# A change to a kernel

A Trainium2 kernel in Tile for eight cores. Each change is traced through the code before it is run; then its result is given, and at the end why.

## The inputs

From the reference program:

~~~python
D_MODEL = 1024
BATCH = 1
SEQ = 256
DEPTH = 2
N_A_LAYERS = DEPTH // 2
N_B_LAYERS = DEPTH - N_A_LAYERS
GDN_HEADS = 8
GDN_HEAD_DIM = D_MODEL // GDN_HEADS
GDN_WIDTH = GDN_HEADS * GDN_HEAD_DIM
CONV_K = 4
GDN_CHUNK = 64
A_IN_COLS = 4 * GDN_WIDTH + 2 * GDN_HEADS
MOBA_HEADS = 8
MOBA_HEAD_DIM = D_MODEL // MOBA_HEADS
MOBA_WIDTH = MOBA_HEADS * MOBA_HEAD_DIM
MOBA_BLOCK = 256
MOBA_TOP_K = 3
MOBA_Q_CHUNK = 32
DEEPNORM_ALPHA = (2 * DEPTH) ** 0.25
DEEPNORM_BETA = (8 * DEPTH) ** -0.25
LN_EPS = 1e-5
RMS_EPS = 1e-6
kernel_name = "yoco_gated_deltanet_moba_deepnorm"
_drawn_inputs = setup_float32
def setup_float32(seed: int = 0) -> dict:
    key = jax.random.key(0)
    ks = jax.random.split(key, 16)
    nrm = jax.random.normal
    f32 = jnp.float32
    x = nrm(ks[0], (BATCH, SEQ, D_MODEL), f32)
    a_w_in = nrm(ks[1], (N_A_LAYERS, D_MODEL, A_IN_COLS), f32) * D_MODEL ** -0.5
    a_conv_w = nrm(ks[2], (N_A_LAYERS, CONV_K, 3 * GDN_WIDTH), f32) * CONV_K ** -0.5
    a_A_log = jnp.log(jax.random.uniform(ks[3], (N_A_LAYERS, GDN_HEADS), f32, 1.0, 16.0))
    dt = jnp.exp(jax.random.uniform(ks[4], (N_A_LAYERS, GDN_HEADS), f32,
                                    math.log(1e-3), math.log(1e-1)))
    a_dt_bias = jnp.log(jnp.expm1(dt))
    a_norm_w = 1.0 + 0.02 * nrm(ks[5], (N_A_LAYERS, GDN_HEAD_DIM), f32)
    a_w_out = nrm(ks[6], (N_A_LAYERS, GDN_WIDTH, D_MODEL), f32) * GDN_WIDTH ** -0.5 * DEEPNORM_BETA
    a_ln_g = 1.0 + 0.02 * nrm(ks[7], (N_A_LAYERS, D_MODEL), f32)
    a_ln_b = 0.02 * nrm(ks[8], (N_A_LAYERS, D_MODEL), f32)
    b_w_kv = nrm(ks[9], (D_MODEL, 2 * MOBA_WIDTH), f32) * D_MODEL ** -0.5
    b_w_in = nrm(ks[10], (N_B_LAYERS, D_MODEL, 2 * MOBA_WIDTH), f32) * D_MODEL ** -0.5
    b_w_out = nrm(ks[11], (N_B_LAYERS, MOBA_WIDTH, D_MODEL), f32) * MOBA_WIDTH ** -0.5 * DEEPNORM_BETA
    b_ln_g = 1.0 + 0.02 * nrm(ks[12], (N_B_LAYERS, D_MODEL), f32)
    b_ln_b = 0.02 * nrm(ks[13], (N_B_LAYERS, D_MODEL), f32)
    return {"x": x, "a_w_in": a_w_in, "a_conv_w": a_conv_w, "a_A_log": a_A_log,
            "a_dt_bias": a_dt_bias, "a_norm_w": a_norm_w, "a_w_out": a_w_out,
            "a_ln_g": a_ln_g, "a_ln_b": a_ln_b, "b_w_kv": b_w_kv, "b_w_in": b_w_in,
            "b_w_out": b_w_out, "b_ln_g": b_ln_g, "b_ln_b": b_ln_b}
def setup_float32(seed=0):
    import zlib
    import numpy as np
    out = dict(_drawn_inputs(seed))
    spreads = {}
    factors = {'a_norm_w': 8.0, 'a_ln_g': 2.864, 'a_ln_b': 2.924, 'b_ln_g': 2.884, 'b_ln_b': 2.747}
    for name, (base, spread) in spreads.items():
        noise = np.random.default_rng([zlib.crc32(name.encode()), seed]).standard_normal(out[name].shape)
        drawn = base * np.exp(spread * noise) if base else spread * noise
        out[name] = __import__('jax').numpy.asarray(drawn.astype(out[name].dtype))
    for name, factor in factors.items():
        out[name] = (out[name] * factor).astype(out[name].dtype)
    return out
def setup_inputs():
    return {k: jnp.asarray(v).astype(jnp.bfloat16) for k, v in setup_float32(0).items()}
~~~

## The kernel

This version passes the check below.

~~~python
import numpy as np
import ml_dtypes
from concourse import mybir
import concourse.bass as bass
BF = mybir.dt.bfloat16
F32 = mybir.dt.float32
ACT = mybir.ActivationFunctionType
OP = mybir.AluOpType
AX = mybir.AxisListType
ET = mybir.EngineType
GROUPS = [list(range(8))]
ALPHA = float((2 * 2) ** 0.25)
SC = float(128 ** -0.5)
def input_shard_spec():
    return {}
def _consts():
    i = np.arange(128)
    I, J = i[:, None], i[None, :]
    low = I > J
    m2 = -1.0 * (low & (I // 2 == J // 2))
    m8 = -1.0 * (low & (I // 8 == J // 8) & (I // 2 != J // 2))
    m32 = -1.0 * (low & (I // 32 == J // 32) & (I // 8 != J // 8))
    m128 = -1.0 * (low & (I // 32 != J // 32))
    up = 1.0 * (J >= I)
    cneg = -1e30 * (J > I)
    b16 = np.concatenate([m2, m8, m32, m128, up, cneg], axis=1).astype(ml_dtypes.bfloat16)
    blk = ((1.0 / 1024) * (I % 32 == J % 32)).astype(np.float32)
    return b16, blk
def kernel(tc, ins, outs):
    nc = tc.nc
    out = outs[0]
    b16_np, blk_np = _consts()
    cb_d = nc.inline_tensor(b16_np, name="cb16")
    blk_d = nc.inline_tensor(blk_np, name="cblk")
    from contextlib import ExitStack
    with ExitStack() as st:
        sb = st.enter_context(tc.sbuf_pool(name="sb", bufs=1))
        ps = st.enter_context(tc.psum_pool(name="ps", bufs=1))
        st.enter_context(tc.manual_schedule(engines={ET.PE, ET.Activation, ET.DVE, ET.Pool, ET.SP}))
        def T(shape, dt, name):
            return sb.tile(shape, dt, name=name)
        def B(k, shape, name, dt=F32):
            return ps.tile(shape, dt, name=name, tag=f"b{k}", bufs=1)
        V, S, G, P, Y = nc.vector, nc.scalar, nc.gpsimd, nc.tensor, nc.sync
        x_sb = T([128, 4, 2, 256], BF, "x_sb")
        xv = ins["x"][0].rearrange("(a p) (q c) -> p q a c", p=128, c=256)
        Y.dma_start(out=x_sb[:, 0], in_=xv[:, 0])
        S.dma_start(out=x_sb[:, 1], in_=xv[:, 1])
        Y.dma_start(out=x_sb[:, 2], in_=xv[:, 2])
        S.dma_start(out=x_sb[:, 3], in_=xv[:, 3])
        dum = T([128, 512], BF, "dum")
        V.memset(dum[:], 0.0)
        pid = Y.partition_id()
        pidv = V.partition_id()
        WA = T([128, 4, 8, 128], BF, "WA")
        wav = ins["a_w_in"][0].rearrange("(a p) c -> p a c", p=128)
        a_off = [1024, 2048, 0, 3072]
        wab = T([128, 8, 16], BF, "wab")
        S.dma_start(out=wab[:], in_=ins["a_w_in"][0, :, 4096:4112].rearrange("(a p) c -> p a c", p=128))
        al = T([128, 2, 8], BF, "al")
        Y.dma_start(out=WA[:, 0, 0:4], in_=wav[:, 0:4, bass.ds(pid * 128 + a_off[0], 128)])
        cwr = T([4, 3, 128], BF, "cwr")
        cwv = ins["a_conv_w"][0].rearrange("j (s r) -> j s r", s=3)
        Y.dma_start(out=cwr[:], in_=cwv[:, :, bass.ds(pid * 128, 128)])
        Y.dma_start(out=WA[:, 0, 4:8], in_=wav[:, 4:8, bass.ds(pid * 128 + a_off[0], 128)])
        cb = T([128, 6, 128], BF, "cb")
        Y.dma_start(out=cb[:], in_=cb_d[:, :].rearrange("p (a c) -> p a c", c=128))
        M2, M8, M32, M128, UP, CNEG = (cb[:, k, :] for k in range(6))
        for s in (1, 2, 3):
            Y.dma_start(out=WA[:, s], in_=wav[:, :, bass.ds(pid * 128 + a_off[s], 128)])
        BLKt = T([128, 128], F32, "BLKt")
        Y.dma_start(out=BLKt[:], in_=blk_d[:, :])
        BLK = BLKt[:]
        nwr = T([1, 128], BF, "nwr")
        Y.dma_start(out=nwr[:], in_=ins["a_norm_w"][0:1, :])
        xres = T([128, 256], BF, "xres")
        Y.dma_start(out=xres[:], in_=ins["x"][0, bass.ds(pid * 32, 32), :].rearrange("t (j f) -> j t f", f=256))
        rows = T([128, 4, 256], BF, "rows")
        def load_rows(r, nm):
            Y.dma_start(out=rows[:, r, :], in_=ins[nm][0:1, :].rearrange("o (j f) -> j o f", f=256).to_broadcast([4, 32, 256]))
        WO1 = T([128, 8, 1024], BF, "WO1")
        wo1v = ins["a_w_out"][0].rearrange("(a p) c -> p a c", p=128)
        for a in range(4):
            Y.dma_start(out=WO1[:, 2 * a:2 * a + 2], in_=wo1v[:, 2 * a:2 * a + 2])
        WB = T([128, 4, 8, 128], BF, "WB")
        kvv = ins["b_w_kv"].rearrange("(a p) c -> p a c", p=128)
        qzv = ins["b_w_in"][0].rearrange("(a p) c -> p a c", p=128)
        Y.dma_start(out=WB[:, 0], in_=kvv[:, :, bass.ds(pid * 128, 128)])
        Y.dma_start(out=WB[:, 1], in_=qzv[:, :, bass.ds(pid * 128, 128)])
        Y.dma_start(out=WB[:, 2], in_=qzv[:, :, bass.ds(pid * 128 + 1024, 128)])
        Y.dma_start(out=WB[:, 3], in_=kvv[:, :, bass.ds(pid * 128 + 1024, 128)])
        load_rows(0, "a_ln_g")
        load_rows(1, "a_ln_b")
        WO2 = T([128, 8, 1024], BF, "WO2")
        wo2v = ins["b_w_out"][0].rearrange("(a p) c -> p a c", p=128)
        IDN = T([128, 128], BF, "IDN")
        G.memset(IDN[:], 0.0)
        G.affine_select(out=IDN[:], in_=IDN[:], compare_op=OP.not_equal, fill=1.0, base=0, pattern=[[-1, 128]], channel_multiplier=1)
        G.dma_start(out=al[:, 0, :], in_=ins["a_A_log"][0:1, :].partition_broadcast(128))
        G.dma_start(out=al[:, 1, :], in_=ins["a_dt_bias"][0:1, :].partition_broadcast(128))
        TRI = T([128, 128], F32, "TRI")
        G.memset(TRI[:], 1.0)
        G.affine_select(out=TRI[:], in_=TRI[:], compare_op=OP.is_ge, fill=0.0, base=0, pattern=[[1, 128]], channel_multiplier=-1)
        cst = T([128, 8], F32, "cst")
        V.memset(cst[:, 0:1], float(np.e))
        V.memset(cst[:, 1:2], 4e-6)
        V.memset(cst[:, 2:3], 0.0)
        V.memset(cst[:, 4:6], -0.5)
        V.memset(cst[:, 6:8], 0.5)
        ep = T([1, 2], F32, "ep")
        V.memset(ep[:, 0:1], 0.0)
        V.memset(ep[:, 1:2], 1e-5 / (ALPHA * ALPHA))
        onef = T([128, 128], F32, "onef")
        V.memset(onef[:], 1.0)
        ones = T([128, 1], BF, "ones")
        V.memset(ones[:], 1.0)
        onesq = T([128, 128], BF, "onesq")
        V.memset(onesq[:], 1.0)
        pre = T([128, 3, 260], BF, "pre")
        V.memset(pre[:, :, 0:4], 0.0)
        scr = T([128, 1], F32, "scr")
        S.activation(scr[:], cst[:, 2:3], ACT.Softplus)
        nw = [0]
        def warm(n, bk, cols=512):
            nw[0] += 1
            w = B(bk, [128, 512], f"wm{nw[0]}")
            for _ in range(n):
                P.matmul(w[:, 0:cols], dum[:, 0:128], dum[:, 0:cols], start=True, stop=True)
        def mm(o, *pairs):
            for n, (a, b) in enumerate(pairs):
                P.matmul(o, a[:], b[:], start=(n == 0), stop=(n == len(pairs) - 1))
        warm(4, 7)
        warm(1, 7, 128)
        xT = T([128, 8, 256], BF, "xT")
        for q in range(4):
            if q < 3:
                pt = B(q, [128, 2, 256], f"pt{q}", BF)
                pts = [pt[:, 0, :], pt[:, 1, :]]
            else:
                pts = [B(3 + c, [128, 256], f"pt3{c}", BF)[:] for c in range(2)]
            for c in range(2):
                for t in range(2):
                    P.transpose(pts[c][:, 128 * t:128 * t + 128], x_sb[:, q, t, 128 * c:128 * c + 128], IDN[:])
            if q < 3:
                V.tensor_copy(xT[:, 2 * q:2 * q + 2, :], pt[:])
            else:
                V.tensor_copy(xT[:, 6, :], pts[0])
                S.copy(xT[:, 7, :], pts[1])
        pg = B(0, [128, 2, 16], "pg")
        for t in range(2):
            for k in range(8):
                P.matmul(pg[:, t, :], xT[:, k, 128 * t:128 * t + 128], wab[:, k, :], start=(k == 0), stop=(k == 7))
        pcw = B(1, [128, 3, 4], "pcw", BF)
        ppk = B(2, [128, 256], "ppk")
        for k in range(4):
            P.matmul(ppk[:], WA[:, 0, k, :], xT[:, k, :], start=(k == 0), stop=False)
        for s in range(3):
            P.transpose(pcw[:, s, :], cwr[:, s, :], IDN[0:4, 0:4])
        for k in range(4, 8):
            P.matmul(ppk[:], WA[:, 0, k, :], xT[:, k, :], start=False, stop=(k == 7))
        alf = T([128, 2], F32, "alf")
        V.tensor_copy(alf[:], al[:, :, bass.ds(pidv, 1)].rearrange("p a o -> p (a o)"))
        ea = T([128, 1], F32, "ea")
        G.tensor_tensor(ea[:], cst[:, 0:1], alf[:, 0:1], OP.pow)
        ga = T([128, 2], F32, "ga")
        V.tensor_scalar(ga[:], pg[:, :, bass.ds(pidv + 8, 1)].rearrange("p a o -> p (a o)"), alf[:, 1:2], None, OP.add)
        gb = T([128, 2], F32, "gb")
        V.tensor_copy(gb[:], pg[:, :, bass.ds(pidv, 1)].rearrange("p a o -> p (a o)"))
        sp = T([128, 2], F32, "sp")
        S.activation(sp[:], ga[:], ACT.Softplus)
        tb = T([128, 2], F32, "tb")
        S.activation(tb[:], gb[:], ACT.Tanh, scale=0.5)
        gg = T([128, 2], F32, "gg")
        V.tensor_scalar(gg[:], sp[:], ea[:], -1.0, OP.mult, OP.mult)
        cw = T([128, 12], F32, "cw")
        cwb = T([128, 12], BF, "cwb")
        V.tensor_copy(cwb[:], pcw[:].rearrange("p s j -> p (s j)"))
        V.tensor_copy(cw[:], pcw[:].rearrange("p s j -> p (s j)"))
        diag = T([128, 3, 4, 128], BF, "diag")
        def mkdiag(s, j0, j1):
            G.tensor_tensor(diag[:, s, j0:j1, :], IDN[:].unsqueeze(1).to_broadcast([128, j1 - j0, 128]),
                            cwb[:, 4 * s + j0:4 * s + j1].unsqueeze(2).to_broadcast([128, j1 - j0, 128]), OP.mult)
        mkdiag(1, 2, 4)
        for j in range(2):
            V.tensor_scalar(diag[:, 1, j, :], IDN[:], cw[:, 4 + j:5 + j], None, OP.mult)
        mkdiag(2, 0, 4)
        mkdiag(0, 0, 4)
        V.tensor_copy(pre[:, 0, 4:260], ppk[:])
        gbc = [gg[:, t:t + 1].to_broadcast([128, 128]) for t in range(2)]
        pgr = [B(7, [128, 128], "pgr0"), B(3, [128, 128], "pgr1")]
        pgc = B(6, [128, 2], "pgc")
        P.matmul(pgc[:, 0:1], TRI[:], gg[:, 0:1], start=True, stop=True)
        P.matmul(pgc[:, 1:2], onef[:], gg[:, 0:1], start=True, stop=False)
        P.matmul(pgc[:, 1:2], TRI[:], gg[:, 1:2], start=False, stop=True)
        P.matmul(pgr[0][:], gbc[0], TRI[:], start=True, stop=True)
        pck = B(2, [128, 256], "pck")
        for j in range(4):
            P.matmul(pck[:], diag[:, 1, j, :], pre[:, 0, 1 + j:257 + j], start=(j == 0), stop=(j == 3))
        P.matmul(pgr[1][:], gbc[0], onef[:], start=True, stop=False)
        P.matmul(pgr[1][:], gbc[1], TRI[:], start=False, stop=True)
        gcc = T([128, 2], F32, "gcc")
        ngc = T([128, 2], F32, "ngc")
        V.tensor_scalar_mul(ngc[:], pgc[:], -1.0)
        V.tensor_copy(gcc[:], pgc[:])
        beta = T([128, 2], F32, "beta")
        V.tensor_scalar(beta[:], tb[:], 0.5, 0.5, OP.mult, OP.add)
        dl = T([128, 2, 128], F32, "dl")
        E = T([128, 2, 128], BF, "E")
        BD10 = T([128, 128], BF, "BD10")
        DT = T([128, 3, 128], BF, "DT")
        thk = T([128, 256], F32, "thk")
        S.activation(dl[:, 0, :], pgr[0][:], ACT.Abs, bias=ngc[:, 0:1])
        S.activation(E[:, 0, :], dl[:, 0, :], ACT.Exp, scale=-1.0)
        S.activation(thk[:], pck[:], ACT.Tanh, scale=0.5)
        S.activation(dl[:, 1, :], pgr[1][:], ACT.Abs, bias=ngc[:, 1:2])
        S.activation(E[:, 1, :], dl[:, 1, :], ACT.Exp, scale=-1.0)
        S.activation(BD10[:], pgr[0][:], ACT.Exp, scale=-1.0, bias=gcc[:, 1:2])
        S.activation(DT[:, 2, :], pgr[1][:], ACT.Exp, bias=ngc[:, 0:1])
        sT = T([128, 2, 256], BF, "sT")
        kT, qT = sT[:, 0, :], sT[:, 1, :]
        EM = T([128, 2, 2, 128], BF, "EM")
        Eb = T([128, 2, 128], BF, "Eb")
        k2 = T([128, 256], BF, "k2")
        V.scalar_tensor_tensor(EM[:, 0, 0, :], E[:, 0, :], beta[:, 0:1], M2, OP.mult, OP.mult)
        V.scalar_tensor_tensor(EM[:, 1, 0, :], E[:, 0, :], beta[:, 0:1], M8, OP.mult, OP.mult)
        V.scalar_tensor_tensor(kT, thk[:], 1.0, pck[:], OP.add, OP.mult)
        V.tensor_tensor(k2[:], kT, kT, OP.mult)
        pss = B(5, [128, 2], "pss")
        pG = [B(4, [128, 2, 128], "pG0"), B(6, [128, 128], "pG1")]
        P.matmul(pss[:, 0:2], onef[0:1, :], cst[0:1, 1:2].to_broadcast([1, 2]), start=True, stop=False)
        ppv = B(0, [128, 256], "ppv")
        for k in range(8):
            P.matmul(ppv[:], WA[:, 1, k, :], xT[:, k, :], start=(k == 0), stop=(k == 7))
        kt = [kT[:, 0:128], kT[:, 128:256]]
        mm(pG[0][:, 0, :], (kt[0], kt[0]))
        for t in range(2):
            P.matmul(pss[:, t:t + 1], k2[:, 128 * t:128 * t + 128], ones[:], start=False, stop=(t == 1))
        mm(pG[1][:], (kt[1], kt[1]))
        mm(pG[0][:, 1, :], (kt[1], kt[0]))
        ppq = B(1, [128, 256], "ppq")
        for k in range(8):
            P.matmul(ppq[:], WA[:, 2, k, :], xT[:, k, :], start=(k == 0), stop=(k == 7))
        rc = T([128, 2], F32, "rc")
        for n, m in enumerate([M2, M8]):
            V.scalar_tensor_tensor(EM[:, n, 1, :], E[:, 1, :], beta[:, 1:2], m, OP.mult, OP.mult)
        V.reciprocal(rc[:], pss[:])
        C2 = [T([128, 128], BF, f"C2_{t}") for t in range(2)]
        C2t = [T([128, 128], BF, f"C2t_{t}") for t in range(2)]
        C8 = [T([128, 128], BF, f"C8_{t}") for t in range(2)]
        Ak = T([128, 2, 128], BF, "Ak")
        for t in range(2):
            G.tensor_scalar(Eb[:, t, :], E[:, t, :], beta[:, t:t + 1], None, OP.mult)
        S.activation(Ak[:, 1, :], pG[1][:], ACT.Copy, scale=rc[:, 1:2])
        V.scalar_tensor_tensor(C2[0][:], pG[0][:, 0, :], rc[:, 0:1], EM[:, 0, 0, :], OP.mult, OP.mult)
        V.transpose(C2t[0][:], C2[0][:])
        V.scalar_tensor_tensor(C8[0][:], pG[0][:, 0, :], rc[:, 0:1], EM[:, 1, 0, :], OP.mult, OP.mult)
        V.tensor_tensor(C2[1][:], Ak[:, 1, :], EM[:, 0, 1, :], OP.mult)
        V.transpose(C2t[1][:], C2[1][:])
        V.tensor_tensor(C8[1][:], Ak[:, 1, :], EM[:, 1, 1, :], OP.mult)
        S.copy(pre[:, 1, 4:260], ppv[:])
        X, Xt = [0, 0], [0, 0]
        for t in range(2):
            X[t], Xt[t] = T([128, 128], BF, f"X2_{t}"), T([128, 128], BF, f"X2t_{t}")
        for t in range(1):
            G.tensor_tensor(X[t][:], C2[t][:], IDN[:], OP.add)
            G.tensor_tensor(Xt[t][:], C2t[t][:], IDN[:], OP.add)
        Cm = T([128, 2, 2, 128], BF, "Cm")
        C10 = T([128, 128], BF, "C10")
        nb1 = T([128, 1], F32, "nb1")
        H = {}
        def f_ak():
            S.activation(Ak[:, 0, :], pG[0][:, 0, :], ACT.Copy, scale=rc[:, 0:1])
            G.tensor_tensor(Ak[:], Ak[:], Eb[:], OP.mult)
            G.tensor_tensor(Cm[:, 0], Ak[:], M32.unsqueeze(1).to_broadcast([128, 2, 128]), OP.mult)
            G.tensor_tensor(rk[:], rc[:], cst[:, 6:8], OP.pow)
            G.tensor_tensor(bvk[:], rk[:], beta[:], OP.mult)
            G.tensor_tensor(Cm[:, 1], Ak[:], M128.unsqueeze(1).to_broadcast([128, 2, 128]), OP.mult)
            G.tensor_tensor(DT[:, 0:2, :], E[:], UP.unsqueeze(1).to_broadcast([128, 2, 128]), OP.mult)
        rk = T([128, 2], F32, "rk")
        bvk = T([128, 2], F32, "bvk")
        def f_vconv():
            H["pcv"] = B(0, [128, 2, 128], "pcv")
            for t in range(2):
                for j in range(4):
                    P.matmul(H["pcv"][:, t, :], pre[:, 1, 1 + j + 128 * t:129 + j + 128 * t], diag[:, 2, j, :], start=(j == 0), stop=(j == 3))
            H["thv"] = T([128, 2, 128], F32, "thv")
            S.activation(H["thv"][:], H["pcv"][:], ACT.Tanh, scale=0.5)
        bv = T([128, 2, 128], BF, "bv")
        def f_v2():
            vs = T([128, 2, 128], F32, "vs")
            V.scalar_tensor_tensor(vs[:], H["thv"][:], 1.0, H["pcv"][:], OP.add, OP.mult)
            for t in range(2):
                G.tensor_scalar(bv[:, t, :], vs[:, t, :], bvk[:, t:t + 1], None, OP.mult)
        def f_qpre():
            S.copy(pre[:, 2, 4:260], ppq[:])
        def f_c10():
            V.tensor_scalar_mul(nb1[:], beta[:, 1:2], -1.0)
            V.tensor_scalar(BD10[:], BD10[:], nb1[:], None, OP.mult)
            V.scalar_tensor_tensor(C10[:], pG[0][:, 1, :], rc[:, 1:2], BD10[:], OP.mult, OP.mult)
        def f_qconv():
            H["pcq"] = B(1, [128, 256], "pcq")
            for j in range(4):
                P.matmul(H["pcq"][:], diag[:, 0, j, :], pre[:, 2, 1 + j:257 + j], start=(j == 0), stop=(j == 3))
            H["thq"] = T([128, 256], F32, "thq")
            S.activation(H["thq"][:], H["pcq"][:], ACT.Tanh, scale=0.5)
        q2 = T([128, 256], BF, "q2")
        def f_q2():
            V.scalar_tensor_tensor(qT, H["thq"][:], 1.0, H["pcq"][:], OP.add, OP.mult)
            S.activation(q2[:], qT, ACT.Square, scale=0.256)
        PT = T([128, 3, 128], BF, "PT")
        def f_pP():
            H["pP"] = B(4, [128, 3, 128], "pP")
            for n, (j, i) in enumerate([(0, 0), (1, 1), (0, 1)]):
                P.matmul(H["pP"][:, n, :], kT[:, 128 * j:128 * j + 128], qT[:, 128 * i:128 * i + 128], start=True, stop=True)
        def f_pt():
            V.tensor_tensor(PT[:], H["pP"][:], DT[:], OP.mult)
        eps2 = T([128, 2], F32, "eps2")
        nwf = T([128, 1], F32, "nwf")
        def f_eps():
            H["pe2"] = pe2 = B(6, [128, 3], "pe2")
            for t in range(2):
                P.matmul(pe2[:, t:t + 1], q2[:, 128 * t:128 * t + 128], ones[:], start=True, stop=True)
            P.matmul(pe2[:, 2:3], nwr[:], ones[0:1, :], start=True, stop=True)
        def f_eps2():
            pe2 = H["pe2"]
            V.tensor_scalar_add(eps2[:], pe2[:, 0:2], 2.62144e-7)
            V.tensor_scalar_mul(nwf[:], pe2[:, 2:3], 0.5 * float(128 ** 0.5) / ALPHA)
        def f_zproj(t):
            def f():
                if t == 0:
                    H["pz"] = B(0, [128, 2, 128], "pz")
                for k in range(8):
                    P.matmul(H["pz"][:, t, :], xT[:, k, 128 * t:128 * t + 128], WA[:, 3, k, :], start=(k == 0), stop=(k == 7))
                if t == 1:
                    H["thz"] = T([128, 2, 128], F32, "thz")
                    S.activation(H["thz"][:], H["pz"][:], ACT.Tanh, scale=0.5)
            return f
        zs = T([128, 2, 128], F32, "zs")
        def f_z2():
            V.scalar_tensor_tensor(zs[:], H["thz"][:], 1.0, H["pz"][:], OP.add, OP.mult)
        plan = {"N0": [f_ak, f_qpre], "Y0": [f_vconv], "X0": [f_qconv, f_c10], "N1": [f_v2], "Y1": [f_zproj(0), f_q2],
                "X1": [f_pP, f_zproj(1)], "N2": [f_pt, f_eps], "Y2": [f_z2], "L0": [f_eps2]}
        def fill(key):
            for f in plan[key]:
                f()
        BV, BS = (2, 5), (3, 7)
        def sbt(name, t):
            return T([128, 128], BF, f"{name}_{t}")
        N, Nt, R, Yy, Yt = [0, 0], [0, 0], [0, 0], [0, 0], [0, 0]
        for lv in range(3):
            for t in range(2):
                C = C8[t][:] if lv == 0 else Cm[:, lv - 1, t, :]
                pv, px = B(BV[t], [128, 128], f"pNt{lv}_{t}"), B(BS[t], [128, 128], f"pN{lv}_{t}")
                if lv == 0:
                    mm(px[:], (IDN, C), (C2t[t], C))
                    mm(pv[:], (C, IDN), (C, C2t[t]))
                else:
                    mm(pv[:], (C, Xt[t]))
                    mm(px[:], (Xt[t], C))
                N[t], Nt[t] = sbt(f"N{lv}", t), sbt(f"Nt{lv}", t)
                V.tensor_copy(Nt[t][:], pv[:])
                S.copy(N[t][:], px[:])
                if lv == 0 and t == 1:
                    V.tensor_tensor(X[t][:], C2[t][:], IDN[:], OP.add)
                    V.tensor_tensor(Xt[t][:], C2t[t][:], IDN[:], OP.add)
            fill(f"N{lv}")
            for t in range(2):
                last = lv == 2 and t == 1
                pv, px = B(BV[t], [128, 128], f"pY{lv}_{t}"), B(BS[t], [128, 3, 128], f"pR{lv}_{t}")
                mm(pv[:], (Nt[t], X[t]))
                mm(px[:, 0, :], (N[t], Nt[t]))
                mm(px[:, 1, :], (IDN, Xt[t]), (X[t], Nt[t]))
                if last:
                    mm(px[:, 2, :], (Nt[t], N[t]))
                RY = T([128, 3, 128], BF, f"RY{lv}_{t}")
                Yy[t] = sbt(f"Y{lv}", t)
                V.tensor_tensor(Yy[t][:], pv[:], X[t][:], OP.add)
                n = 3 if last else 2
                S.copy(RY[:, 0:n, :], px[:, 0:n, :])
                R[t], Yt[t] = RY[:, 0, :], RY[:, 1, :]
                if last:
                    N2 = RY[:, 2, :]
            fill(f"Y{lv}")
            if lv == 2:
                break
            for t in range(2):
                pv, px = B(BV[t], [128, 128], f"pXt{lv}_{t}"), B(BS[t], [128, 128], f"pX{lv}_{t}")
                mm(pv[:], (Yy[t], R[t]))
                mm(px[:], (IDN, Yy[t]), (R[t], Yy[t]))
                X[t], Xt[t] = sbt(f"X{lv}", t), sbt(f"Xt{lv}", t)
                V.tensor_tensor(Xt[t][:], pv[:], Yt[t], OP.add)
                S.copy(X[t][:], px[:])
            fill(f"X{lv}")
        pk1 = B(7, [128, 2, 128], "pk1")
        py0 = B(5, [128, 2, 128], "py0")
        PT00, PT11, PT01 = PT[:, 0, :], PT[:, 1, :], PT[:, 2, :]
        mm(py0[:, 0, :], (Yt[0], bv[:, 0, :]))
        mm(py0[:, 1, :], (Yt[1], bv[:, 1, :]))
        mm(pk1[:, 0, :], (Yt[1], C10))
        mm(pk1[:, 1, :], (IDN, PT11), (N2, PT11))
        y0 = T([128, 2, 128], BF, "y0")
        KQ = T([128, 2, 128], BF, "KQ")
        warm(2, 6)
        V.tensor_copy(y0[:], py0[:])
        S.copy(KQ[:], pk1[:])
        fill("L0")
        pu = B(2, [128, 2, 128], "pu")
        pm = B(3, [128, 128], "pm")
        mm(pu[:, 0, :], (R[0], y0[:, 0, :]))
        mm(pu[:, 1, :], (R[1], y0[:, 1, :]))
        mm(pm[:], (IDN, PT01), (KQ[:, 0, :], KQ[:, 1, :]))
        U = T([128, 2, 128], BF, "U")
        M1 = T([128, 128], BF, "M1")
        V.tensor_tensor(U[:], pu[:], y0[:], OP.add)
        S.copy(M1[:], pm[:])
        warm(2, 6)
        pO = [B(5, [128, 128], "pO0"), B(7, [128, 128], "pO1")]
        mm(pO[0][:], (PT00, U[:, 0, :]))
        mm(pO[1][:], (M1, U[:, 0, :]), (PT11, U[:, 1, :]))
        warm(8, 6)
        CA = 160
        HC = [slice(0, CA), slice(CA, 256)]
        ss = T([128, 2], F32, "ss")
        rr = T([128, 2], F32, "rr")
        se = T([128, 2], F32, "se")
        oS = T([128, 8, 32], BF, "oS")
        dr = T([128, 2, 128], BF, "dr")
        og = T([128, 2, 128], BF, "og")
        jk = [T([128, 128], BF, f"jk{t}") for t in range(2)]
        S.activation(jk[0][:], pO[0][:], ACT.Square, accum_out=ss[:, 0:1])
        S.activation(jk[1][:], pO[1][:], ACT.Square, accum_out=ss[:, 1:2])
        V.tensor_tensor(se[:], ss[:], eps2[:], OP.add)
        G.tensor_tensor(rr[:], se[:], cst[:, 4:6], OP.pow)
        for t in range(2):
            V.tensor_tensor(og[:, t, :], pO[t][:], zs[:, t, :], OP.mult)
        V.tensor_scalar(dr[:, 0, :], IDN[:], rr[:, 0:1], None, OP.mult)
        V.tensor_scalar(dr[:, 1, :], IDN[:], rr[:, 1:2], None, OP.mult)
        for t in range(2):
            poT = B(2 + t, [128, 128], f"poT{t}")
            P.matmul(poT[:], og[:, t, :], dr[:, t, :], start=True, stop=True)
            dst = oS[:, 4 * t:4 * t + 4, :].rearrange("p s t -> p (s t)")
            if t == 0:
                S.activation(dst, poT[:], ACT.Copy, scale=nwf[:])
            else:
                V.tensor_scalar(dst, poT[:], nwf[:], None, OP.mult)
        def alltoall(dst, src):
            with tc.collective(replica_groups=GROUPS, shared_outs=[dst[:]], sems=1) as cc:
                (recv,) = cc.sems
                inc = cc.remote_dma_broadcast_einops(dst[:], src[:], remote_sem=recv, rearrange="R p S f -> S p R f")
                cc.wait_inc(recv, inc, acquire=[dst[:]])
        def allgather(dsts, srcs, pat):
            with tc.collective(replica_groups=GROUPS, shared_outs=[d[:] for d in dsts], sems=len(dsts)) as cc:
                incs = [cc.remote_dma_broadcast_einops(d[:], s[:], remote_sem=r, repeat=pat) for d, s, r in zip(dsts, srcs, cc.sems)]
                for d, r, i in zip(dsts, cc.sems, incs):
                    cc.wait_inc(r, i, acquire=[d[:]])
        oR = T([128, 8, 32], BF, "oR")
        alltoall(oR, oS)
        S.activation(scr[:], cst[:, 0:1], ACT.Sqrt)
        def out_proj(src, W, py):
            for c in range(2):
                for h in range(8):
                    for j in range(4):
                        P.matmul(py[c][32 * j:32 * j + 32, :], src[:, h, :], W[:, h, 256 * j + HC[c].start:256 * j + HC[c].stop],
                                 start=False, stop=(h == 7))
        py1 = [B(4 + c, [128, HC[c].stop - HC[c].start], f"py1{c}") for c in range(2)]
        for c in range(2):
            P.matmul(py1[c][:], IDN[:], xres[:, HC[c]], start=True, stop=False)
        pxt = [B(c, [128, 128], f"pxt{c}") for c in range(2)]
        for c in range(2):
            P.matmul(pxt[c][:], rows[:, 1, 128 * c:128 * c + 128], IDN[:], start=True, stop=False)
        warm(5, 6)
        out_proj(oR, WO1, py1)
        V.tensor_copy(WO2[:, 0:4, 0:1], oR[:, 0, 0:4].unsqueeze(2))
        for a in range(2):
            Y.dma_start(out=WO2[:, 2 * a:2 * a + 2], in_=wo2v[:, 2 * a:2 * a + 2])
        def ln_stats(py, name, bk, fills):
            st_ = T([128, 2, 2], F32, "st" + name)
            pst = B(bk, [128, 2], "pst" + name)
            P.matmul(pst[:], onef[0:1, :], ep[0:1, :], start=True, stop=False)
            for c in range(2):
                n = HC[c].stop - HC[c].start
                junk = T([128, n], BF, f"jk{name}{c}")
                if c == 0:
                    V.reduce_sum(st_[:, c, 0:1], py[c][:], axis=AX.X)
                    S.activation(junk[:], py[c][:], ACT.Square, accum_out=st_[:, c, 1:2])
                else:
                    junk2 = T([128, n], F32, f"jl{name}{c}")
                    V.tensor_scalar(junk2[:], py[c][:], 1.0, None, OP.mult, OP.add, accum_out=st_[:, c, 0:1])
                    V.scalar_tensor_tensor(junk[:], junk2[:], 1.0, junk2[:], OP.mult, OP.mult, accum_out=st_[:, c, 1:2])
                P.matmul(pst[:], BLK, st_[:, c, :], start=False, stop=(c == 1))
                if fills[c]:
                    warm(fills[c], 7)
            nmv = T([128, 1], F32, "nmv" + name)
            nme = T([128, 1], F32, "nme" + name)
            V.tensor_scalar(nme[:], pst[:, 0:1], pst[:, 0:1], -1.0, OP.mult, OP.mult)
            V.tensor_scalar(nmv[:], pst[:, 0:1], -1.0, None, OP.mult)
            sd = T([128, 1], F32, "sd" + name)
            S.activation(sd[:], pst[:, 1:2], ACT.Sqrt, bias=nme[:])
            return nmv, sd
        nmv1, sd1 = ln_stats(py1, "1", 3, (1, 5))
        rs1 = T([128, 1], F32, "rs1")
        ub = T([128, 256], BF, "ub")
        dl1 = T([128, 128], BF, "dl1")
        def centred(o, py, nmv, gain, c):
            V.scalar_tensor_tensor(o[:, HC[c]], py[c][:], nmv[:], gain[:, HC[c]], OP.add, OP.mult)
        centred(ub, py1, nmv1, rows[:, 0, :], 0)
        V.reciprocal(rs1[:], sd1[:])
        V.tensor_scalar(dl1[:], IDN[:], rs1[:], None, OP.mult)
        centred(ub, py1, nmv1, rows[:, 0, :], 1)
        xall = [T([128, 4, 8, 32], BF, f"xall{c}") for c in range(2)]
        xnT = [T([128, 4, 32], BF, f"xnT{c}") for c in range(2)]
        for c in range(2):
            P.matmul(pxt[c][:], ub[:, 128 * c:128 * c + 128], dl1[:], start=False, stop=True)
            dst = xnT[c][:].rearrange("p j t -> p (j t)")
            if c == 0:
                V.tensor_copy(dst, pxt[c][:])
            else:
                S.copy(dst, pxt[c][:])
        S.activation(scr[:], cst[:, 2:3], ACT.Exp)
        allgather(xall, xnT, "R p j t -> S p j R t")
        warm(7, 7)
        x1 = T([128, 256], F32, "x1")
        u1 = T([128, 256], F32, "u1")
        x1h = T([128, 256], BF, "x1h")
        x1l = T([128, 256], BF, "x1l")
        for c in range(2):
            centred(u1, py1, nmv1, rows[:, 0, :], c)
        V.scalar_tensor_tensor(x1[:], u1[:], rs1[:], rows[:, 1, :], OP.mult, OP.add)
        V.tensor_copy(x1h[:], x1[:])
        V.tensor_tensor(x1l[:], x1[:], x1h[:], OP.subtract)
        pS0 = B(4, [128, 128], "pS0")
        pS1 = B(6, [128, 256], "pS1")
        P.matmul(pS0[:], IDN[:], CNEG, start=True, stop=False)
        P.matmul(pS1[:, 128:256], IDN[:], CNEG, start=True, stop=False)
        pk = B(0, [128, 256], "pk")
        pq = B(1, [128, 256], "pq")
        pvb = B(2, [128, 2, 128], "pvb")
        pz2 = B(3, [128, 256], "pz2")
        def flat(c, j):
            return xall[c][:, j].rearrange("p r t -> p (r t)")
        def proj(p, s, c):
            for j in range(4):
                P.matmul(p[:], WB[:, s, 2 * j + c, :], flat(c, j), start=(c == 0 and j == 0), stop=(c == 1 and j == 3))
        def projv(t):
            for k in range(8):
                P.matmul(pvb[:, t, :], xall[k % 2][:, k // 2, 4 * t:4 * t + 4, :].rearrange("p r t -> p (r t)"), WB[:, 3, k, :],
                         start=(k == 0), stop=(k == 7))
        V.tensor_copy(WO2[:, 4:8, 0:1], xall[1][:, 0, 0, 0:4].unsqueeze(2))
        for a in range(2, 4):
            Y.dma_start(out=WO2[:, 2 * a:2 * a + 2], in_=wo2v[:, 2 * a:2 * a + 2])
        load_rows(2, "b_ln_g")
        load_rows(3, "b_ln_b")
        proj(pk, 0, 0)
        proj(pq, 1, 0)
        proj(pk, 0, 1)
        proj(pq, 1, 1)
        kq = T([128, 2, 256], BF, "kq")
        V.tensor_copy(kq[:, 0, :], pk[:])
        S.activation(kq[:, 1, :], pq[:], ACT.Copy, scale=SC)
        proj(pz2, 2, 0)
        kb = [kq[:, 0, 0:128], kq[:, 0, 128:256]]
        qb = [kq[:, 1, 0:128], kq[:, 1, 128:256]]
        P.matmul(pS0[:], qb[0], kb[0], start=False, stop=True)
        P.matmul(pS1[:, 128:256], qb[1], kb[1], start=False, stop=True)
        P.matmul(pS1[:, 0:128], qb[1], kb[0], start=True, stop=True)
        nm = T([128, 2], BF, "nm")
        V.reduce_max(nm[:, 0:1], pS0[:], axis=AX.X, negate=True)
        V.reduce_max(nm[:, 1:2], pS1[:], axis=AX.X, negate=True)
        proj(pz2, 2, 1)
        thz2 = T([128, 256], F32, "thz2")
        zs2 = T([128, 256], F32, "zs2")
        S.activation(thz2[:], pz2[:], ACT.Tanh, scale=0.5)
        V.scalar_tensor_tensor(zs2[:], thz2[:], 1.0, pz2[:], OP.add, OP.mult)
        nmb = [nm[:, t:t + 1].to_broadcast([128, 128]) for t in range(2)]
        pTs = B(0, [128, 3, 128], "pTs")
        for n, (j, i) in enumerate([(0, 0), (0, 1), (1, 1)]):
            P.matmul(pTs[:, n, :], kb[j], qb[i], start=True, stop=False)
            if i == j:
                P.matmul(pTs[:, n, :], CNEG, IDN[:], start=False, stop=False)
            P.matmul(pTs[:, n, :], nmb[i], IDN[:], start=False, stop=True)
        PT2 = T([128, 3, 128], BF, "PT2")
        S.activation(PT2[:, 0, :], pTs[:, 0, :], ACT.Exp)
        S.activation(PT2[:, 1:3, :], pTs[:, 1:3, :], ACT.Exp)
        projv(0)
        projv(1)
        vB = T([128, 2, 128], BF, "vB")
        V.tensor_copy(vB[:], pvb[:])
        zr = T([128, 256], F32, "zr")
        psm = [B(1, [128, 128], "psm0"), B(3, [128, 128], "psm1")]
        rcs = T([128, 2, 128], F32, "rcs")
        oneb = onesq[:]
        pO2 = [B(5, [128, 128], "pO20"), B(7, [128, 128], "pO21")]
        mm(psm[0][:], (oneb, PT2[:, 0, :]))
        mm(pO2[0][:], (vB[:, 0, :], PT2[:, 0, :]))
        mm(psm[1][:], (oneb, PT2[:, 1, :]), (oneb, PT2[:, 2, :]))
        mm(pO2[1][:], (vB[:, 0, :], PT2[:, 1, :]), (vB[:, 1, :], PT2[:, 2, :]))
        oS2 = T([128, 8, 32], BF, "oS2")
        for t in range(2):
            V.reciprocal(rcs[:, t, :], psm[t][:])
            V.tensor_tensor(zr[:, 128 * t:128 * t + 128], zs2[:, 128 * t:128 * t + 128], rcs[:, t, :], OP.mult)
            V.scalar_tensor_tensor(oS2[:, 4 * t:4 * t + 4, :].rearrange("p s t -> p (s t)"), pO2[t][:], 0.5 / ALPHA,
                                   zr[:, 128 * t:128 * t + 128], OP.mult, OP.mult)
        S.activation(scr[:], cst[:, 0:1], ACT.Sqrt)
        oR2 = T([128, 8, 32], BF, "oR2")
        alltoall(oR2, oS2)
        py2 = [B(2 + c, [128, HC[c].stop - HC[c].start], f"py2{c}") for c in range(2)]
        for c in range(2):
            P.matmul(py2[c][:], IDN[:], x1h[:, HC[c]], start=True, stop=False)
            P.matmul(py2[c][:], IDN[:], x1l[:, HC[c]], start=False, stop=False)
        warm(3, 6)
        out_proj(oR2, WO2, py2)
        nmv2, sd2 = ln_stats(py2, "2", 4, (0, 0))
        u2 = T([128, 256], F32, "u2")
        rs2 = T([128, 1], F32, "rs2")
        for c in range(2):
            centred(u2, py2, nmv2, rows[:, 2, :], c)
        V.reciprocal(rs2[:], sd2[:])
        x2 = T([128, 256], BF, "x2")
        V.scalar_tensor_tensor(x2[:], u2[:], rs2[:], rows[:, 3, :], OP.mult, OP.add)
        xo = T([128, 8, 256], BF, "xo")
        blocks = [slice(32 * j, 32 * j + 32) for j in range(4)]
        allgather([xo[b] for b in blocks], [x2[b] for b in blocks], "R p f -> S p R f")
        ov = out[0].rearrange("(r t) (j f) -> j t r f", t=32, f=256)
        for j in range(4):
            Y.dma_start(out=ov[j], in_=xo[blocks[j]])
~~~

## The check

Each version is built for the chip and then run in the instruction-level simulator with its race detector on. The run must end, and the outputs must be finite and agree with the reference within bounds. A version can fail by a data race, a semaphore race, a deadlock, NaN or inf, wrong values, a read of memory that it has not written, or a refusal by the build. The simulator fills memory that was never written with NaN and refuses most reads of bytes that still belong to an earlier tile. Tile gives a tile its slot at its first write; tiles of one tag take their slots in the order in which the code first writes them, while other ready work may be reordered; a deadlock over slots is found when the kernel is built.

## Change 1, to the kernel above

~~~diff
--- before.py
+++ after.py
@@ -400,7 +400,7 @@
         mm(pk1[:, 1, :], (IDN, PT11), (N2, PT11))
         y0 = T([128, 2, 128], BF, "y0")
         KQ = T([128, 2, 128], BF, "KQ")
-        warm(2, 6)
+        warm(2, 1)
         V.tensor_copy(y0[:], py0[:])
         S.copy(KQ[:], pk1[:])
         fill("L0")
@@ -413,11 +413,11 @@
         M1 = T([128, 128], BF, "M1")
         V.tensor_tensor(U[:], pu[:], y0[:], OP.add)
         S.copy(M1[:], pm[:])
-        warm(2, 6)
+        warm(2, 1)
         pO = [B(5, [128, 128], "pO0"), B(7, [128, 128], "pO1")]
         mm(pO[0][:], (PT00, U[:, 0, :]))
         mm(pO[1][:], (M1, U[:, 0, :]), (PT11, U[:, 1, :]))
-        warm(8, 6)
+        warm(6, 6)
         CA = 160
         HC = [slice(0, CA), slice(CA, 256)]
         ss = T([128, 2], F32, "ss")
@@ -453,6 +453,10 @@
                 incs = [cc.remote_dma_broadcast_einops(d[:], s[:], remote_sem=r, repeat=pat) for d, s, r in zip(dsts, srcs, cc.sems)]
                 for d, r, i in zip(dsts, cc.sems, incs):
                     cc.wait_inc(r, i, acquire=[d[:]])
+        def stat_bank(name, bk):
+            pst = B(bk, [128, 2], "pst" + name)
+            P.matmul(pst[:], onef[0:1, :], ep[0:1, :], start=True, stop=False)
+            return pst
         oR = T([128, 8, 32], BF, "oR")
         alltoall(oR, oS)
         S.activation(scr[:], cst[:, 0:1], ACT.Sqrt)
@@ -468,15 +472,14 @@
         pxt = [B(c, [128, 128], f"pxt{c}") for c in range(2)]
         for c in range(2):
             P.matmul(pxt[c][:], rows[:, 1, 128 * c:128 * c + 128], IDN[:], start=True, stop=False)
+        pst1 = stat_bank("1", 3)
         warm(5, 6)
         out_proj(oR, WO1, py1)
         V.tensor_copy(WO2[:, 0:4, 0:1], oR[:, 0, 0:4].unsqueeze(2))
         for a in range(2):
             Y.dma_start(out=WO2[:, 2 * a:2 * a + 2], in_=wo2v[:, 2 * a:2 * a + 2])
-        def ln_stats(py, name, bk, fills):
+        def ln_stats(py, name, pst, fill):
             st_ = T([128, 2, 2], F32, "st" + name)
-            pst = B(bk, [128, 2], "pst" + name)
-            P.matmul(pst[:], onef[0:1, :], ep[0:1, :], start=True, stop=False)
             for c in range(2):
                 n = HC[c].stop - HC[c].start
                 junk = T([128, n], BF, f"jk{name}{c}")
@@ -488,8 +491,8 @@
                     V.tensor_scalar(junk2[:], py[c][:], 1.0, None, OP.mult, OP.add, accum_out=st_[:, c, 0:1])
                     V.scalar_tensor_tensor(junk[:], junk2[:], 1.0, junk2[:], OP.mult, OP.mult, accum_out=st_[:, c, 1:2])
                 P.matmul(pst[:], BLK, st_[:, c, :], start=False, stop=(c == 1))
-                if fills[c]:
-                    warm(fills[c], 7)
+            if fill:
+                warm(fill, 7)
             nmv = T([128, 1], F32, "nmv" + name)
             nme = T([128, 1], F32, "nme" + name)
             V.tensor_scalar(nme[:], pst[:, 0:1], pst[:, 0:1], -1.0, OP.mult, OP.mult)
@@ -497,7 +500,7 @@
             sd = T([128, 1], F32, "sd" + name)
             S.activation(sd[:], pst[:, 1:2], ACT.Sqrt, bias=nme[:])
             return nmv, sd
-        nmv1, sd1 = ln_stats(py1, "1", 3, (1, 5))
+        nmv1, sd1 = ln_stats(py1, "1", pst1, 4)
         rs1 = T([128, 1], F32, "rs1")
         ub = T([128, 256], BF, "ub")
         dl1 = T([128, 128], BF, "dl1")
@@ -517,8 +520,9 @@
             else:
                 S.copy(dst, pxt[c][:])
         S.activation(scr[:], cst[:, 2:3], ACT.Exp)
-        allgather(xall, xnT, "R p j t -> S p j R t")
-        warm(7, 7)
+        halves = [(c, slice(2 * h, 2 * h + 2)) for c in range(2) for h in range(2)]
+        allgather([xall[c][:, h] for c, h in halves], [xnT[c][:, h] for c, h in halves], "R p j t -> S p j R t")
+        warm(5, 7)
         x1 = T([128, 256], F32, "x1")
         u1 = T([128, 256], F32, "u1")
         x1h = T([128, 256], BF, "x1h")
@@ -534,70 +538,77 @@
         P.matmul(pS1[:, 128:256], IDN[:], CNEG, start=True, stop=False)
         pk = B(0, [128, 256], "pk")
         pq = B(1, [128, 256], "pq")
-        pvb = B(2, [128, 2, 128], "pvb")
+        pvb = [B(2, [128, 128], "pvb0"), B(7, [128, 128], "pvb1")]
         pz2 = B(3, [128, 256], "pz2")
-        def flat(c, j):
-            return xall[c][:, j].rearrange("p r t -> p (r t)")
-        def proj(p, s, c):
-            for j in range(4):
-                P.matmul(p[:], WB[:, s, 2 * j + c, :], flat(c, j), start=(c == 0 and j == 0), stop=(c == 1 and j == 3))
+        def proj(p, s, c, h):
+            for j in (2 * h, 2 * h + 1):
+                P.matmul(p[:], WB[:, s, 2 * j + c, :], xall[c][:, j].rearrange("p r t -> p (r t)"),
+                         start=(c == 0 and j == 0), stop=(c == 1 and j == 3))
         def projv(t):
             for k in range(8):
-                P.matmul(pvb[:, t, :], xall[k % 2][:, k // 2, 4 * t:4 * t + 4, :].rearrange("p r t -> p (r t)"), WB[:, 3, k, :],
+                P.matmul(pvb[t][:], xall[k % 2][:, k // 2, 4 * t:4 * t + 4, :].rearrange("p r t -> p (r t)"), WB[:, 3, k, :],
                          start=(k == 0), stop=(k == 7))
+        for c in range(2):
+            for h in range(2):
+                proj(pk, 0, c, h)
+                proj(pq, 1, c, h)
         V.tensor_copy(WO2[:, 4:8, 0:1], xall[1][:, 0, 0, 0:4].unsqueeze(2))
         for a in range(2, 4):
             Y.dma_start(out=WO2[:, 2 * a:2 * a + 2], in_=wo2v[:, 2 * a:2 * a + 2])
         load_rows(2, "b_ln_g")
         load_rows(3, "b_ln_b")
-        proj(pk, 0, 0)
-        proj(pq, 1, 0)
-        proj(pk, 0, 1)
-        proj(pq, 1, 1)
         kq = T([128, 2, 256], BF, "kq")
         V.tensor_copy(kq[:, 0, :], pk[:])
         S.activation(kq[:, 1, :], pq[:], ACT.Copy, scale=SC)
-        proj(pz2, 2, 0)
+        proj(pz2, 2, 0, 0)
+        proj(pz2, 2, 0, 1)
         kb = [kq[:, 0, 0:128], kq[:, 0, 128:256]]
         qb = [kq[:, 1, 0:128], kq[:, 1, 128:256]]
         P.matmul(pS0[:], qb[0], kb[0], start=False, stop=True)
         P.matmul(pS1[:, 128:256], qb[1], kb[1], start=False, stop=True)
         P.matmul(pS1[:, 0:128], qb[1], kb[0], start=True, stop=True)
-        nm = T([128, 2], BF, "nm")
+        nm = T([128, 2], F32, "nm")
         V.reduce_max(nm[:, 0:1], pS0[:], axis=AX.X, negate=True)
         V.reduce_max(nm[:, 1:2], pS1[:], axis=AX.X, negate=True)
-        proj(pz2, 2, 1)
+        proj(pz2, 2, 1, 0)
+        proj(pz2, 2, 1, 1)
+        Pe = T([128, 3, 128], BF, "Pe")
+        sm = T([128, 2], F32, "sm")
+        S.activation(Pe[:, 0, :], pS0[:], ACT.Exp, bias=nm[:, 0:1], accum_out=sm[:, 0:1])
+        S.activation(Pe[:, 1:3, :].rearrange("p a b -> p (a b)"), pS1[:], ACT.Exp, bias=nm[:, 1:2], accum_out=sm[:, 1:2])
         thz2 = T([128, 256], F32, "thz2")
         zs2 = T([128, 256], F32, "zs2")
+        zr = T([128, 256], F32, "zr")
         S.activation(thz2[:], pz2[:], ACT.Tanh, scale=0.5)
+        rsm = T([128, 2], F32, "rsm")
+        dgs = T([128, 2, 128], BF, "dgs")
+        vB = T([128, 2, 128], BF, "vB")
+        PT2 = T([128, 3, 128], BF, "PT2")
+        pT0 = B(0, [128, 2, 128], "pT0")
+        pT1 = B(1, [128, 128], "pT1")
+        pbc = B(4, [128, 2, 128], "pbc")
+        projv(0)
+        mm(pT0[:, 0, :], (Pe[:, 0, :], IDN))
+        projv(1)
+        mm(pT1[:], (Pe[:, 1, :], IDN))
+        mm(pT0[:, 1, :], (Pe[:, 2, :], IDN))
+        for t in range(2):
+            P.matmul(pbc[:, t, :], onesq[:], dgs[:, t, :], start=True, stop=True)
+        V.reciprocal(rsm[:, 0:1], sm[:, 0:1])
+        V.tensor_copy(vB[:, 0, :], pvb[0][:])
+        V.tensor_scalar(dgs[:, 0, :], IDN[:], rsm[:, 0:1], None, OP.mult)
+        V.reciprocal(rsm[:, 1:2], sm[:, 1:2])
         V.scalar_tensor_tensor(zs2[:], thz2[:], 1.0, pz2[:], OP.add, OP.mult)
-        nmb = [nm[:, t:t + 1].to_broadcast([128, 128]) for t in range(2)]
-        pTs = B(0, [128, 3, 128], "pTs")
-        for n, (j, i) in enumerate([(0, 0), (0, 1), (1, 1)]):
-            P.matmul(pTs[:, n, :], kb[j], qb[i], start=True, stop=False)
-            if i == j:
-                P.matmul(pTs[:, n, :], CNEG, IDN[:], start=False, stop=False)
-            P.matmul(pTs[:, n, :], nmb[i], IDN[:], start=False, stop=True)
-        PT2 = T([128, 3, 128], BF, "PT2")
-        S.activation(PT2[:, 0, :], pTs[:, 0, :], ACT.Exp)
-        S.activation(PT2[:, 1:3, :], pTs[:, 1:3, :], ACT.Exp)
-        projv(0)
-        projv(1)
-        vB = T([128, 2, 128], BF, "vB")
-        V.tensor_copy(vB[:], pvb[:])
-        zr = T([128, 256], F32, "zr")
-        psm = [B(1, [128, 128], "psm0"), B(3, [128, 128], "psm1")]
-        rcs = T([128, 2, 128], F32, "rcs")
-        oneb = onesq[:]
-        pO2 = [B(5, [128, 128], "pO20"), B(7, [128, 128], "pO21")]
-        mm(psm[0][:], (oneb, PT2[:, 0, :]))
+        V.tensor_scalar(dgs[:, 1, :], IDN[:], rsm[:, 1:2], None, OP.mult)
+        S.copy(vB[:, 1, :], pvb[1][:])
+        V.tensor_copy(PT2[:, 0:2, :], pT0[:])
+        S.copy(PT2[:, 2, :], pT1[:])
+        pO2 = [B(5, [128, 128], "pO20"), B(6, [128, 128], "pO21")]
         mm(pO2[0][:], (vB[:, 0, :], PT2[:, 0, :]))
-        mm(psm[1][:], (oneb, PT2[:, 1, :]), (oneb, PT2[:, 2, :]))
-        mm(pO2[1][:], (vB[:, 0, :], PT2[:, 1, :]), (vB[:, 1, :], PT2[:, 2, :]))
+        mm(pO2[1][:], (vB[:, 0, :], PT2[:, 2, :]), (vB[:, 1, :], PT2[:, 1, :]))
+        V.tensor_tensor(zr[:], zs2[:], pbc[:].rearrange("p a b -> p (a b)"), OP.mult)
         oS2 = T([128, 8, 32], BF, "oS2")
         for t in range(2):
-            V.reciprocal(rcs[:, t, :], psm[t][:])
-            V.tensor_tensor(zr[:, 128 * t:128 * t + 128], zs2[:, 128 * t:128 * t + 128], rcs[:, t, :], OP.mult)
             V.scalar_tensor_tensor(oS2[:, 4 * t:4 * t + 4, :].rearrange("p s t -> p (s t)"), pO2[t][:], 0.5 / ALPHA,
                                    zr[:, 128 * t:128 * t + 128], OP.mult, OP.mult)
         S.activation(scr[:], cst[:, 0:1], ACT.Sqrt)
@@ -607,9 +618,10 @@
         for c in range(2):
             P.matmul(py2[c][:], IDN[:], x1h[:, HC[c]], start=True, stop=False)
             P.matmul(py2[c][:], IDN[:], x1l[:, HC[c]], start=False, stop=False)
-        warm(3, 6)
+        pst2 = stat_bank("2", 4)
+        warm(6, 6)
         out_proj(oR2, WO2, py2)
-        nmv2, sd2 = ln_stats(py2, "2", 4, (0, 0))
+        nmv2, sd2 = ln_stats(py2, "2", pst2, 0)
         u2 = T([128, 256], F32, "u2")
         rs2 = T([128, 1], F32, "rs2")
         for c in range(2):
~~~

### Trace

1. The hunks in diff order.
 - `warm(2, 6)` becomes `warm(2, 1)` twice, and `warm(8, 6)` becomes `warm(6, 6)`: PSUM tags b1 and b6.
 - `stat_bank` is new: the `pst` tile and its seed matmul move out of `ln_stats`. `pst1` is on b3 and `pst2` on b4, both before `out_proj`.
 - `ln_stats` takes `pst` and one `fill`; its warm matmuls on b7 come after both statistics matmuls.
 - The gather of `xall` is cut in four by `halves`, so four semaphores. `warm(7, 7)` becomes `warm(5, 7)`.
 - `pvb` becomes two tiles, on b2 and b7. `proj` takes a half index `h`, and the pk/pq projections move ahead of the `WO2` copy.
 - `nm` becomes F32. Softmax is computed with queries on partitions: `Pe`, `sm`, `rsm`, `dgs`, and PSUM tiles `pT0` (b0), `pT1` (b1), `pbc` (b4). `pO21` moves from b7 to b6.
 - `warm(3, 6)` becomes `warm(6, 6)`; the second `ln_stats` call takes `pst2`.

2. Warm banks. Does b1 have an earlier tile whose reader comes later? The previous b1 tile is `pcq`, read by the tanh in `f_qconv` and by `f_q2` under `plan["Y1"]`. `fill("Y1")` is written well before `pk1`, so both readers precede the warm matmuls. The next b1 tile is `pxt1`, after them. On b6, `pe2` is now followed by `warm(6, 6)`, after `fill("L0")` has written its two reads in `f_eps2`. Both banks close.

3. `stat_bank`. `pst1` on b3 follows `poT1`, whose reader `V.tensor_scalar(dst, poT[:], nwf[:], ...)` is written before `alltoall(oR, oS)`. The seed `onef[0:1, :]` by `ep[0:1, :]` has start=True, and nothing else is written in b3 until the two BLK matmuls, which use start=False. The Trainium skill's PSUM page says a start clears written-bits over the bank and quadrants, and no second start falls in that bank in between. `py1` sits on b4 and b5, `pxt` on b0 and b1. This closes for the first norm.

4. `ln_stats` warm. b7 held `pO1`, read by the square and by `og` earlier. `fill` is 4, then 0, and `if fill:` skips the second. The new `pst` argument is a tile that both callers pass. Closes.

5. Gather in halves. `halves` is (0, 0:2), (0, 2:4), (1, 0:2), (1, 2:4). Source `xnT[c][:, h]` is [128, 2, 32]; destination `xall[c][:, h]` is [128, 2, 8, 32], matching "R p j t -> S p j R t". `sems=len(dsts)` is 4, and the zip pairs each wait with its own semaphore and increment. All four regions are disjoint and together cover j = 0..3 for both c. `dst` in the xnT loop writes all 128 columns first. Closes.

6. `proj`. For h=0 the j values are 0 and 1; for h=1 they are 2 and 3. The start falls at c=0, j=0 and the stop at c=1, j=3. Calls run c=0 h=0, c=0 h=1, c=1 h=0, c=1 h=1, so each of pk, pq and pz2 sums eight terms with one start. pk and pq are in separate banks, so interleaving them does not clear bits. Closes.

7. `pvb` banks. b2 previously held `poT0`; b7 held the warm tiles, with no reader. `pvb1` is read by `S.copy(vB[:, 1, :], pvb[1][:])`. `py2[0]` takes b2 later, after `pvb0` has been copied. Closes.

8. Scores and exp. pS1 columns 128:256 get CNEG with start, then qb1·kb1 without start, then columns 0:128 start=True. That last start clears bits, not data, and the other half is already complete. Both `Pe` activations read pS with an F32 per-partition bias and give an F32 `accum_out`. `Pe` slot 1 is (q1, k0) and slot 2 is (q1, k1). `nm` is written by both reduce_max lines first. Closes.

9. Transposes by matmul. `mm(pT0[:, 0, :], (Pe[:, 0, :], IDN))` gives Pe0 transposed; `pT1` is slot 1 transposed; `pT0[:, 1, :]` is slot 2 transposed. `PT2[:, 0:2]` becomes (k0,q0), (k1,q1), and `PT2[:, 2]` becomes (k0,q1). pO2[1] uses `vB[:, 0]` with slot 2 and `vB[:, 1]` with slot 1: consistent. b0 and b1 held pk and pq, both copied to `kq` earlier.

10. The row-sum broadcast. Who writes `dgs` before its first read? The tile is created by `dgs = T([128, 2, 128], BF, "dgs")`, which writes nothing. The first access in the text is
 `P.matmul(pbc[:, t, :], onesq[:], dgs[:, t, :], start=True, stop=True)` for t=0 and t=1. The writes follow:
 `V.tensor_scalar(dgs[:, 0, :], IDN[:], rsm[:, 0:1], None, OP.mult)` and the same for slot 1. Between `T(...)` and the matmul stand only PE instructions (`projv`, `mm`), none of which names `dgs`. No earlier tile called `dgs` exists, and every `T` call makes its own tile.

11. Could a different order rescue it? Tile derives dependencies from the access history as instructions are traced. When the matmul is traced, `dgs` has no writer, so there is nothing to wait for; the later vector write becomes a write after the read and is ordered behind it. Engines running in parallel do not turn this into a wait of PE for DVE. Nor does `manual_schedule` name any edge from the `tensor_scalar` lines to this matmul. Both trips read 128 columns never written.

12. What follows if the read went on? The `sb` pool has distinct names and bufs=1, so the bytes of `dgs` are fresh and hold NaN; a slot is given only at the first write, which comes later in the code. `pbc` would be NaN, then `zr[:]`, `oS2`, and every row of the output. The fault is met first at the read itself.

13. Remaining places. `rsm` is written slot by slot before each `dgs` write; `sm` by the exps. `zr` reads `pbc` on b4, which `pst2` takes later. b4's previous tile `pS0` has its last reader, the first exp, before `pbc`. `pO21` on b6 follows pS1's exp; the later `warm(6, 6)` comes after the pO2 readers. No separate fault appears there.

14. Weighing. The banks, the four-way gather and the transposed layout hold. The matmul into `pbc` stands ahead of both writes of its moving operand `dgs`, on every schedule. The forecast is failure by a read of memory never written; a NaN report, or a builder refusal of the unwritten tile, are the less likely forms of the same fault.

Verdict before the run: it reads memory that it has not written, or goes out of bounds (chance of passing: 3 in 100).

### Result

The version read memory that it had not written, or went out of bounds.

~~~text
concourse.bass_interp.WorkerFailure: Worker process crashed during simulation: 1 (exit code 1), 2 (exit code 1), 3 (exit code 1), 4 (exit code 1), 5 (exit code 1), 6 (exit code 1), 7 (exit code 1), 8 (exit code 1)
Worker 1 raised RuntimeError: Attempt to read data for sbuf tensor dgs_855 (id: 150) accessed memory that's uninitialized
(The other workers' errors are in this exception's `raised`, and on stderr.)
~~~

## Trying a fix

Step 10 found it: `dgs_855` in Worker 1's message is the tile `dgs`, read by the two `pbc` matmuls traced ahead of both `V.tensor_scalar` writes. The repair moves those matmuls below the second write, giving each slot's read a writer to wait for.

~~~diff
--- before.py
+++ after.py
@@ -593,6 +593,4 @@
         mm(pT1[:], (Pe[:, 1, :], IDN))
         mm(pT0[:, 1, :], (Pe[:, 2, :], IDN))
-        for t in range(2):
-            P.matmul(pbc[:, t, :], onesq[:], dgs[:, t, :], start=True, stop=True)
         V.reciprocal(rsm[:, 0:1], sm[:, 0:1])
         V.tensor_copy(vB[:, 0, :], pvb[0][:])
@@ -601,4 +599,6 @@
         V.scalar_tensor_tensor(zs2[:], thz2[:], 1.0, pz2[:], OP.add, OP.mult)
         V.tensor_scalar(dgs[:, 1, :], IDN[:], rsm[:, 1:2], None, OP.mult)
+        for t in range(2):
+            P.matmul(pbc[:, t, :], onesq[:], dgs[:, t, :], start=True, stop=True)
         S.copy(vB[:, 1, :], pvb[1][:])
         V.tensor_copy(PT2[:, 0:2, :], pT0[:])
~~~

Both slots of `dgs` are now written before the `pbc` matmuls, which still precede the `zr` read and the `pst2` tile of bank b4. The vector writes need only `sm` and `IDN`, so no cycle of waits arises. The tensor order does not change: the `pbc` matmuls still stand after `mm(pT0[:, 1, :], ...)` and before `pO2`. The remaining risk is a fault that the first one hid: rounding of the reciprocals to bfloat16, or the four-way gather. Both appear sound, so passing is likely. Chance of passing: 88 in 100.

The patched version passed the check.

The run confirms that moving the loop cures the fault; the patched version was not run on a chip. All of the change is kept. The forecast's "need only `sm` and `IDN`" is true of data alone: in queue order slot 1's write also follows the `vB` copy and `zs2`, whose inputs come from earlier matmuls. The `pO2` matmuls queue behind `pbc` as they did in the failed version, but `pbc` now waits for the writes of `dgs`; the loop could also stand below them, above `zr`.

## Why change 1 failed

The rule: Tile takes dependencies from the access history in code order, so a read traced before its tile has a writer waits for no write of that tile, and the later write is ordered behind the read. It rests on the run and on the stated check, which refuses reads of unwritten memory. Before the change there was no `dgs`: the row sums came from matmuls on `PT2`, whose `Exp` activations stood above them.

A chip would be harmed too (not run): `pbc` would be built from whatever SBUF held, and it scales `zr`, then `oS2` and the output.

The trace in hindsight. The forecast was right, and steps 10 and 11 decided it.

Step 12's chain of NaN from `pbc` to every row of the output was not tested, because the run stopped at the read; nothing printed contradicts it for the simulator, which fills unwritten memory with NaN. Step 10's "only PE instructions (`projv`, `mm`)" between tile creation and matmul holds: the rest there are `T` and `B` calls.

The patched version's pass agrees with steps 2 to 9 and 13, which found no fault in the banks, the four-way gather or the transposed layout, as far as the simulator checks them.

To carry over. When a change adds a tile and moves or adds its consumer, find the first write of that tile in code order and check that it stands above the first read, since Tile orders a later write after the read rather than before it.
